# A change to a kernel

A Trainium2 kernel in raw Bass. Each change is traced through the code before it is run; then its result is given, and at the end why.

## The inputs

From the reference program:

~~~python
D_MODEL = 1024
BATCH = 1
SEQ = 1024
DEPTH = 1
DEC_BATCH = 8
DEC_SEQ = 1
PAST_LEN = 2048
PAGE_SIZE = 128
N_HEADS_NSA = 8
HEAD_DIM = 64
N_KV_HEADS = 2
GQA_GROUP = N_HEADS_NSA // N_KV_HEADS
CMP_BLOCK = 32
CMP_STRIDE = 16
CMP_HIDDEN = 256
SEL_BLOCK = 64
SEL_TOPK = 16
WINDOW = 512
N_BRANCH = 3
HG_HEADS = 4
HG_DK = 128
HG_DV = 128
HG_CHUNK = 32
NSA_WIDTH = N_HEADS_NSA * HEAD_DIM
HG_WIDTH = HG_HEADS * HG_DK
HG_VWIDTH = HG_HEADS * HG_DV
MIX_WIDTH = NSA_WIDTH + HG_VWIDTH
KV_WIDTH = 2 * N_KV_HEADS * HEAD_DIM
IN_SPLITS = (NSA_WIDTH, KV_WIDTH, KV_WIDTH, KV_WIDTH, N_BRANCH * N_HEADS_NSA,
             HG_WIDTH, HG_WIDTH, HG_VWIDTH, HG_VWIDTH)
IN_WIDTH = sum(IN_SPLITS)
D_FF = -(-8 * D_MODEL // (3 * 256)) * 256
D_PLE = 256
SEL_QBLOCK = 64
WIN_QBLOCK = 128
SCALE = HEAD_DIM ** -0.5
NEG_INF = -1e30
FORCED_SCORE = 1e9
EPS = 1e-6
kernel_name = "nsa_hgrn2_parallel_heads_decode_step"
~~~

The reference program's inputs, by name, type and shape:

~~~text
x_prompt: float32 [1, 1024, 1024]
x_sample: float32 [8, 1, 1024]
cache_kv_cmp: float32 [1, 160, 128, 2, 2, 64]
cache_kv_slc: float32 [1, 160, 128, 2, 2, 64]
state_kv_win: float32 [1, 8, 512, 2, 2, 64]
state_hgrn: float32 [1, 8, 4, 128, 128]
page_table: int32 [8, 16]
p_prompt: float32 [1, 1, 1024, 256]
p_sample: float32 [1, 8, 1, 256]
norm_mix: float32 [1, 1024]
w_in: float32 [1, 1024, 3352]
cmp_pos: float32 [1, 2, 32, 64]
cmp_w1: float32 [1, 2, 2048, 256]
cmp_w2: float32 [1, 2, 256, 64]
hg_lb: float32 [2, 512]
norm_nsa_out: float32 [1, 512]
norm_hg_out: float32 [1, 512]
w_out: float32 [1, 1024, 1024]
norm_ffn: float32 [1, 1024]
w_gate_up: float32 [1, 1024, 5632]
w_down: float32 [1, 2816, 1024]
norm_ple: float32 [1, 1024]
w_ple_gate: float32 [1, 1024, 1024]
w_ple_proj: float32 [1, 256, 1024]
norm_final: float32 [1024]
~~~

## The kernel

This version passes the check below. Parts that the changes do not touch are left out, as marked.

~~~python
from contextlib import ExitStack
import concourse.bass as bass
import concourse.mybir as mybir
from concourse.alu_op_type import AluOpType as ALU
import numpy as np
ACT = mybir.ActivationFunctionType
F32 = mybir.dt.float32
I32 = mybir.dt.int32
F32R = mybir.dt.float32r
AX = mybir.AxisListType
P = 128
SEQ, DEC = 1024, 8
T = SEQ + DEC
GROUPS = 3
G = T // GROUPS
DM, DFF, DPLE = 1024, 2816, 256
KC = DM // P
FC = DFF // P
PAGES, PAGE, POOL = 16, 128, 160
HEAD, KVH, GQA = 64, 2, 4
NSA, HG, HGH = 512, 512, 4
# ... lines 22 to 29 left out
TILES = [(i * P, min(P, T - i * P)) for i in range(9)]
# ... lines 31 to 34 left out
class Chain:
    def __init__(self, engine, semaphore, count=0):
        self.engine, self.semaphore, self.count = engine, semaphore, count
# ... lines 38 to 41 left out
class Tensors:
    def __init__(self, dram):
        self.dram = dram
class Overlay:
    def __init__(self, nc, start, size):
        self.nc, self.at, self.end = nc, start, start + size
    def __call__(self, name, shape, dtype=F32):
        tensor = self.nc.alloc_sbuf_tensor_at(name, shape, dtype, offset=self.at)
        self.at += 32 * -(-4 * int(np.prod(shape[1:])) // 32)
# ... lines 51 to 54 left out
    def sem(name):
        USED.append(stack.enter_context(nc.semaphore(name)))
        return USED[-1]
# ... lines 58 to 65 left out
def load_and_split(nc, m):
    with ExitStack() as stack:
        sem = phase(nc, stack)
        SLOTS = 4
        x = stack.enter_context(nc.sbuf_tensor("x_chunk", [P, SLOTS, T], F32))
        squares = stack.enter_context(nc.sbuf_tensor("x_squares", [P, 2, T], F32))
        constants_in, vectors_in = sem("constants_in"), sem("vectors_in")
        arrived = [sem(f"x_arrived{s}") for s in range(SLOTS)]
        high_ready, squared = sem("x_high_ready"), sem("x_squared")
# ... lines 75 to 80 stand in the diff
            sp.dma_start(m.vectors[:], m.dram["vectors"]).then_inc(vectors_in, 16)
            for c in range(KC):
                if c >= SLOTS:
                    sp.wait_ge(low_ready, c - SLOTS + 1)
                    sp.wait_ge(squared, c - SLOTS + 1)
                sp.dma_start(x[:, c % SLOTS], m.dram["x"][:, c]).then_inc(arrived[c % SLOTS], 16)
            pairs = ((m.identity, "identity"), (m.mean_weights, "mean_weights"), (m.intra_mask, "intra_mask"),
# ... lines 88 to 94 stand in the diff
            for c in range(KC):
                act.wait_ge(arrived[c % SLOTS], 16 * (c // SLOTS + 1))
                nc.scalar.activation(m.xn[0][:, c], x[:, c % SLOTS], ACT.Copy,
                                     scale=m.vectors[:, V_MIX + c:V_MIX + c + 1]).then_inc(high_ready, 1)
# ... lines 99 to 104 stand in the diff
            for c in range(KC):
                dve.wait_ge(high_ready, c + 1)
                nc.vector.scalar_tensor_tensor(out=m.xn[1][:, c], in0=x[:, c % SLOTS],
                                               scalar=m.vectors[:, V_MIX + c:V_MIX + c + 1],
                                               in1=m.xn[0][:, c].bitcast(F32), op0=ALU.mult,
                                               op1=ALU.subtract).then_inc(low_ready, 1)
                if c % 2 == 0:
# ... lines 112 to 117 stand in the diff
        @block.gpsimd
        def _(pool):
            nc.gpsimd.memset(odd_total[:], 0.0).then_inc(added[1], 1)
            for c in range(1, KC, 2):
                pool.wait_ge(squared, c + 1)
                pool.wait_ge(added[1], c // 2 + 1)
                nc.gpsimd.tensor_tensor(odd_total[:], odd_total[:], squares[:, 1], ALU.add).then_inc(added[1], 1)
class NormFactor:
    def __init__(self, nc, m, sem, name, banks):
        self.nc, self.m, self.banks = nc, m, banks
        self.mean_ready = sem(f"{name}_mean_ready")
        self.root_ready = sem(f"{name}_root_ready")
        self.ready = sem(f"{name}_factor_ready")
# ... lines 131 to 145 left out
def final_norm(nc, m):
    with ExitStack() as stack:
        sem = phase(nc, stack)
        result = stack.enter_context(nc.sbuf_tensor("result", [P, KC, T], F32))
# ... lines 150 to 159 left out
        def _(dve):
            factor.invert(dve)
            for c in range(KC):
                nc.vector.scalar_tensor_tensor(out=result[:, c], in0=m.h[:, c],
                                               scalar=m.vectors[:, V_FINAL + c:V_FINAL + c + 1],
                                               in1=m.scale[:], op0=ALU.mult, op1=ALU.mult).then_inc(normed, 1)
        @block.sync
        def _(sp):
            for c in range(KC):
                sp.wait_ge(normed, c + 1)
# ... lines 170 to 182 stand in the diff
        self.raw, self.high, self.low = buffers.raw, buffers.high, buffers.low
        self.arrived = [sem(f"{name}_arrived{s}") for s in range(2)]
        self.high_ready = [sem(f"{name}_high_ready{s}") for s in range(2)]
        self.ready = [sem(f"{name}_split_ready{s}") for s in range(2)]
        self.done = [sem(f"{name}_product_done{s}") for s in range(2)]
    def load_all(self, sp, turns):
        def load(weights, turn, s):
            sp.dma_start(self.raw[:, s, 0:weights.counts[s]], weights.source(turn, s)).then_inc(self.arrived[s], 16)
        for s in range(2):
            if self.primed:
                sp.sem_inc(self.arrived[s], 16)
            else:
                load(self.weights, 0, s)
        with sp.Fori(1, turns) as i:
            for s in range(2):
                sp.wait_ge(self.ready[s], i)
                load(self.weights, i, s)
        if self.following:
            for s in range(2):
                sp.wait_ge(self.ready[s], turns)
                load(self.following, 0, s)
            sp.wait_ge(self.arrived[1], 16 * (turns + 1))
    def make_high(self, act, turn, s, first=False, last=False):
        if first and self.primed and s == 0:
            act.sem_inc(self.high_ready[s], 1)
            return
        if last and (s == 1 or not self.following):
            return
        n = (self.following if last else self.weights).counts[s]
        act.wait_ge(self.arrived[s], turn * 16 + 16)
        if not first:
            act.wait_ge(self.done[s], turn * GROUPS)
        self.nc.scalar.activation(self.high[:, s, 0:n], self.raw[:, s, 0:n], ACT.Copy).then_inc(self.high_ready[s], 1)
    def make_low(self, dve, turn, s, first=False, last=False):
        if first and self.primed and s == 0:
            dve.sem_inc(self.ready[s], 1)
            return
        if last and (s == 1 or not self.following):
            return
        n = (self.following if last else self.weights).counts[s]
        dve.wait_ge(self.high_ready[s], turn + 1)
        self.nc.vector.tensor_tensor(self.low[:, s, 0:n], self.raw[:, s, 0:n], self.high[:, s, 0:n].bitcast(F32),
                                     ALU.subtract).then_inc(self.ready[s], 1)
    def product(self, out, s, source, g):
        high, low = source
        n = self.weights.counts[s]
        for k in range(n):
            self.nc.tensor.matmul(out, self.high[:, s, k], high[:, k, cols(g)], start=k == 0, stop=False)
            self.nc.tensor.matmul(out, self.high[:, s, k], low[:, k, cols(g)], start=False, stop=False)
            last = self.nc.tensor.matmul(out, self.low[:, s, k], high[:, k, cols(g)], start=False, stop=k == n - 1)
        return last.then_inc(self.done[s], 1)
def turns_but_last(engine, turns, work):
# ... lines 235 to 245 stand in the diff
        tokens_ready = sem(f"{name}_tokens_ready")
        finished = sem(f"{name}_finished")
        recurrence = DecodeRecurrence(nc, m, stack, sem) if decode else None
        block = stack.enter_context(nc.Block())
        turns = 2 * len(targets)
        @block.sync
# ... lines 252 to 278 left out
        def _(act):
# ... lines 280 to 286 left out
            for s in range(2):
                w.make_high(act, 0, s, first=True)
            if decode:
                for b in range(2):
                    recurrence.load(act, b)
            for c in range(4 * len(targets)):
                target, function = targets[c // 4]
                i, s = c // 2, c % 2
                if i + 1 < turns:
                    w.make_high(act, i + 1, s)
# ... lines 297 to 301 left out
                if decode:
                    recurrence.store(act, c)
                    if 1 <= c < DEC - 1:
                        recurrence.load(act, c + 1)
# ... lines 306 to 308 left out
        def _(dve):
            for s in range(2):
                dve.sem_inc(banks_free[s], GROUPS)
                w.make_low(dve, 0, s, first=True)
# ... lines 313 to 319 left out
            for c in range(4 * len(targets)):
# ... lines 321 to 329 left out
                if i + 1 < turns:
                    w.make_low(dve, i + 1, s)
def lower_bound(nc, m):
    with ExitStack() as stack:
        sem = phase(nc, stack)
# ... lines 335 to 340 left out
        def _(dve):
            step = Chain(dve, step_done)
            step(nc.vector.tensor_tensor(top, a0, a1, ALU.max))
            step(nc.vector.tensor_tensor(shifted[:, 0:4], a0, top, ALU.subtract))
            step(nc.vector.tensor_tensor(shifted[:, 4:8], a1, top, ALU.subtract))
# ... lines 346 to 354 left out
def project_tokens(nc, m, name, groups, keys=(), stores=None):
    with ExitStack() as stack:
        sem = phase(nc, stack)
        raw = stack.enter_context(nc.sbuf_tensor(f"{name}_raw", [P, 2, 512], F32))
        high = stack.enter_context(nc.sbuf_tensor(f"{name}_high", [P, KC, 512], F32R))
        low = stack.enter_context(nc.sbuf_tensor(f"{name}_low", [P, KC, 512], F32R))
        arrived = [sem(f"{name}_arrived{s}") for s in range(2)]
        high_ready = sem(f"{name}_high_ready")
# ... lines 363 to 369 left out
        def _(sp):
            n = 0
            for target, start, width in groups:
                for k in range(KC):
                    if n >= 2:
                        sp.wait_ge(low_ready, n - 1)
                    sp.dma_start(raw[:, n % 2, 0:width],
                                 m.dram["w_token"][:, k, start:start + width]).then_inc(arrived[n % 2], 16)
# ... lines 378 to 384 left out
        def _(pe):
            n = 0
            for group, (target, start, width) in enumerate(groups):
                for i, (first, count) in enumerate(TILES):
# ... lines 389 to 392 left out
                    for k in range(KC):
                        if i == 0:
                            pe.wait_ge(low_ready, group * KC + k + 1)
                        nc.tensor.matmul(out, m.xn[0][:, k, tokens], high[:, k, 0:width], start=k == 0, stop=False)
                        nc.tensor.matmul(out, m.xn[0][:, k, tokens], low[:, k, 0:width], start=False, stop=False)
                        last = nc.tensor.matmul(out, m.xn[1][:, k, tokens], high[:, k, 0:width],
                                                start=False, stop=k == KC - 1)
# ... lines 400 to 414 left out
        def _(dve):
            def make_low(group, k, width):
                n = group * KC + k
                dve.wait_ge(high_ready, n + 1)
                nc.vector.tensor_tensor(low[:, k, 0:width], raw[:, n % 2, 0:width], high[:, k, 0:width].bitcast(F32),
                                        ALU.subtract).then_inc(low_ready, 1)
            n = 0
            for group, (target, start, width) in enumerate(groups):
                for k in range(KC):
                    make_low(group, k, width)
# ... lines 425 to 430 left out
        def _(act):
            n = 0
            for group, (target, start, width) in enumerate(groups):
                if group:
                    act.wait_ge(tile_done, 9 * group)
                for k in range(KC):
                    act.wait_ge(arrived[n % 2], 16 * (n // 2 + 1))
                    nc.scalar.activation(high[:, k, 0:width], raw[:, n % 2, 0:width], ACT.Copy).then_inc(high_ready, 1)
                    n += 1
            step = 0
            for _, keys_t in keys:
                for first, count in ((0, 512), (512, 512), (1024, DEC)):
                    act.wait_ge(turned, step + 1)
                    nc.scalar.activation(keys_t[:, first:first + count], m.bank[6 + step % 2][:, 0:count],
                                         ACT.Copy).then_inc(keys_kept, 1)
                    step += 1
def store_rows(m):
    def stores(sp, kept):
        def store(target, source):
            sp.dma_start(target, source).then_inc(m.rows_stored, 16)
# ... lines 451 to 460 left out
def hgrn_prompt(nc, m):
    with ExitStack() as stack:
        sem = phase(nc, stack)
        def sb(name, shape):
            return stack.enter_context(nc.sbuf_tensor(name, shape, F32))
        W = HGH * P
# ... lines 467 to 469 left out
        decay = sb("chunk_decay", [P, 2, HGH, 4])
        key = sb("hgrn_key", [P, W])
        q_dec, k_inv, k_last = sb("q_dec", [P, 2, HGH, P]), sb("k_inv", [P, HGH, P]), sb("k_last", [P, HGH, P])
        k_rows, values = sb("k_last_rows", [P, 2, HGH, P]), sb("hgrn_values", [P, 2, HGH, P])
        weights = sb("intra_weights", [P, 2, HGH, P])
        state = sb("hgrn_state", [P, 2, HGH, P])
# ... lines 476 to 485 left out
        scores_done = sem("intra_scores_done")
        rows_turned = sem("k_rows_turned")
        rows_kept = sem("k_rows_kept")
        weights_ready = sem("intra_weights_ready")
        update_done = sem("state_update_done")
        state_ready = sem("state_ready")
# ... lines 492 to 497 stand in the diff
            return ap.rearrange("p (h t) -> p h t", h=HGH)
        def window(ap, n):
            return ap[:, :, bass.ds(n * P, P)]
        def over_tiles(engine, work):
            with engine.Fori(0, QT // 2 - 1) as i:
                work(i * 2, 0, 2)
# ... lines 504 to 507 left out
        def _(act):
            act.sem_inc(out_kept, 2)
            act.wait_ge(forget_done, HGH)
            def log(n):
                nc.scalar.activation(heads(logf[:]), window(m.forget, n), ACT.Ln).then_inc(log_ready, 1)
            def factors(n, q, more):
# ... lines 514 to 521 left out
                nc.scalar.activation(k_rows[:, q].rearrange("p h t -> p (h t)"), bank_rows[:], ACT.Copy).then_inc(rows_kept, 1)
                if more:
                    act.wait_ge(k_last_ready, n + 1)
                    log(n + 1)
            def work(n, q, more):
                if more:
                    factors(n + 1, 1 - q, more > 1)
                act.wait_ge(out_done, n + 3)
                nc.scalar.activation(m.v_hg[:, bass.ds(n, 1), :].rearrange("p a f -> p (a f)"), bank_out[q][:],
                                     ACT.Copy).then_inc(out_kept, 1)
# ... lines 532 to 537 stand in the diff
                pool.wait_ge(out_done, n + 1)
                nc.gpsimd.tensor_copy(values[:, q].rearrange("p h t -> p (h t)"),
                                      m.v_hg[:, bass.ds(n, 1), :].rearrange("p a f -> p (a f)")).then_inc(values_ready, 1)
            over_tiles(pool, work)
        @block.vector
        def _(dve):
            nc.vector.memset(state[:, 0], 0.0).then_inc(state_ready, 1)
# ... lines 545 to 547 left out
            for h in range(HGH):
                nc.vector.tensor_scalar(m.forget[:, h], m.forget[:, h], m.lower[:, 4 + h:5 + h],
                                        m.lower[:, h:h + 1], ALU.mult, ALU.add).then_inc(forget_done, 1)
            dve.wait_ge(forget_done, HGH)
            dve.wait_ge(prepared, 2)
            nc.vector.tensor_copy(m.decode_forget[:], m.forget[:, :, SEQ:T])
            nc.vector.tensor_copy(m.decode_q[:], m.q_b[:, :, SEQ:T])
            def cumulate(n):
# ... lines 556 to 560 left out
                nc.vector.tensor_tensor(diff[:].rearrange("p (c s) -> p c s", s=BLOCK32),
                                        c4[:, :, BLOCK32 - 1:BLOCK32].to_broadcast([P, W // BLOCK32, BLOCK32]), c4,
                                        ALU.subtract).then_inc(diff_ready, 1)
# ... lines 564 to 571 left out
            def mask(n, q):
                dve.wait_ge(scores_done, n + 1)
                nc.vector.tensor_tensor(weights[:, q], bank_scores[:].rearrange("p (h t) -> p h t", h=HGH),
                                        m.intra_mask[:].rearrange("p (a t) -> p a t", a=1).to_broadcast([P, HGH, P]),
                                        ALU.mult).then_inc(weights_ready, 1)
            def step(n, q, j):
                dve.wait_ge(update_done, n * 4 + (j + 1))
                dve.wait_ge(state_ready, n * 4 + (j + 1))
                for h in range(HGH):
# ... lines 581 to 589 left out
                    multiply(n + 1, 1 - q)
                step(n, q, 1)
                step(n, q, 2)
                if more:
                    mask(n + 1, 1 - q)
                step(n, q, 3)
            cumulate(0)
# ... lines 597 to 602 stand in the diff
            pe.sem_inc(rows_turned, 1)
            def scores(n, q):
                pe.wait_ge(factors_ready, n + 1)
                for h in range(HGH):
                    last = nc.tensor.matmul(bank_scores[:, h * P:(h + 1) * P], k_inv[:, h], q_dec[:, q, h],
                                            start=True, stop=True)
                last.then_inc(scores_done, 1)
            def turn(n):
                pe.wait_ge(k_last_ready, n + 1)
                for h in range(HGH):
                    last = nc.tensor.transpose(bank_rows[:, h * P:(h + 1) * P], k_last[:, h], m.identity[:])
                last.then_inc(rows_turned, 1)
            def inside(n, q):
# ... lines 616 to 618 left out
                for h in range(HGH):
                    nc.tensor.matmul(bank_out[q][:, h * P:(h + 1) * P], weights[:, q, h], values[:, q, h],
                                     start=h == 0, stop=False, skip_group_check=True)
                pe.wait_ge(rows_kept, n + 1)
            def step(n, q, j):
                rows = slice(j * BLOCK32, (j + 1) * BLOCK32)
                pe.wait_ge(state_ready, n * 4 + max(j, 1))
                for h in range(HGH):
# ... lines 627 to 630 left out
                for h in range(HGH):
                    last = nc.tensor.matmul(bank_out[q][rows, h * P:(h + 1) * P], q_dec[:, q, h, rows],
                                            state[:, j % 2, h], start=False, stop=h == HGH - 1,
# ... lines 634 to 641 left out
                step(n, q, 2)
                if more:
                    turn(n + 1)
                step(n, q, 3).then_inc(out_done, 1)
            scores(0, 0)
            turn(0)
# ... lines 648 to 653 stand in the diff
class DecodeRecurrence:
    def __init__(self, nc, m, stack, sem):
        def sb(name, shape):
            return stack.enter_context(nc.sbuf_tensor(name, shape, F32))
        self.nc, self.m = nc, m
        self.state = sb("decode_state", [P, 2, HGH, P])
        self.outer = sb("decode_outer", [P, HGH, P])
        self.key = sb("decode_key", [P, HGH, DEC])
        self.queries = sb("decode_queries", [P, HGH, DEC, DEC])
        self.query, self.pick = sb("decode_query", [P, 2, HGH, DEC]), sb("decode_pick", [DEC, 2, P])
        self.zeros = sb("decode_zeros", [P, DEC])
        self.loaded = [sem(f"decode_state_loaded{s}") for s in range(2)]
        self.stored = [sem(f"decode_state_stored{s}") for s in range(2)]
        self.prepared = sem("decode_prepared")
        self.staged = sem("decode_staged")
        self.values_spread = sem("decode_values_spread")
        self.outer_ready = sem("decode_outer_ready")
        self.updated = sem("decode_state_updated")
        self.state_read = sem("decode_state_read")
        self.out_done = sem("decode_recurrence_out_done")
        self.kept = sem("decode_out_kept")
        self.bank_values, self.bank_out = m.bank[6], m.bank[7]
    def load(self, act, b):
        if b >= 2:
            act.wait_ge(self.stored[b % 2], 16 * (b // 2))
            act.wait_ge(self.state_read, b - 1)
        act.dma_start(self.state[:, b % 2],
                      self.m.dram["state_hgrn"][b].rearrange("h k v -> k h v")).then_inc(self.loaded[b % 2], 16)
# ... lines 682 to 685 left out
    def finish(self, act):
# ... lines 687 to 689 left out
        self.nc.scalar.activation(self.m.v_hg[0:DEC, 8], self.bank_out[0:DEC], ACT.Copy).then_inc(self.kept, 1)
# ... lines 691 to 704 left out
    def update(self, dve, b):
# ... lines 706 to 709 left out
        for h in range(HGH):
# ... lines 711 to 714 left out
        dve.wait_ge(self.loaded[b % 2], 16 * (b // 2 + 1))
        for h in range(HGH):
# ... lines 717 to 720 left out
    def add_nothing(self, pe, first):
        pe.wait_ge(self.prepared, 1)
        for h in range(HGH):
# ... lines 724 to 731 left out
    def read(self, pe, b, s):
        pe.wait_ge(self.updated, b + 1)
        for h in range(HGH):
# ... lines 735 to 740 left out
def compress(nc, m, prompt):
    with ExitStack() as stack:
        sem = phase(nc, stack)
# ... lines 744 to 749 left out
        def sb(name, shape):
            return stack.enter_context(nc.sbuf_tensor(f"{tag}_{name}", shape, F32))
# ... lines 752 to 756 left out
        high = sb("high_half", [P, KVH, n_half + 1])
        before = sb("hidden_before", [P, 2, KVH, n_half])
# ... lines 759 to 844 left out
        def _(dve):
            nc.vector.memset(high[:], 0.0).then_inc(zeroed, 1)
# ... lines 847 to 855 left out
            def work(n, slot):
                for u in range(UNITS):
                    dve.wait_ge(high_kept, n * UNITS + u + 1)
                    for k in range(KVH):
                        low = m.bank[u][:, 0:width].rearrange("p (a k n) -> p a k n", a=pages, k=KVH)[:, :, k]
                        last = nc.vector.tensor_tensor(
                            before[:, u % 2, k].rearrange("p (a n) -> p a n", a=pages), low,
                            high[:, k, 1:n_half + 1].rearrange("p (a n) -> p a n", a=pages), ALU.add)
# ... lines 864 to 866 left out
        def _(act):
            act.sem_inc(blocks_kept, 2)
            act.wait_ge(zeroed, 3 if prompt else 1)
            def work(n, slot):
                for u in range(UNITS):
                    act.wait_ge(product_done, n * UNITS + u + 1)
                    for k in range(KVH):
                        part = m.bank[u][:, 256:256 + width].rearrange("p (a k n) -> p a k n", a=pages, k=KVH)[:, :, k]
                        last = nc.scalar.activation(high[:, k, 0:n_half].rearrange("p (a n) -> p a n", a=pages), part,
                                                    ACT.Copy)
# ... lines 877 to 882 left out
                nc.scalar.activation(target, m.bank[4][:, 0:n_half], ACT.Copy).then_inc(blocks_kept, 1)
                act.wait_ge(blocks_done, n * 2 + 2)
                target = m.vc_prompt[0:n_half] if prompt else m.vc_cache[:, bass.ds(n, 1)].rearrange("p a n -> p (a n)")
                nc.scalar.activation(target, m.bank[5][0:n_half, 0:P], ACT.Copy).then_inc(blocks_kept, 1)
            over_sequences(act, work)
def prepare_attention(nc, m):
    with ExitStack() as stack:
        sem = phase(nc, stack)
# ... lines 891 to 894 left out
        def _(sp):
            for target, source in zip(m.masks, ("causal_add", "window_add", "cmp_add", "cmp_keep")):
                sp.dma_start(target[:], m.dram[source]).then_inc(masks_in, 16)
# ... lines 898 to 910 left out
def load_pages(sp, m, cache, b, slot, arrived):
    with sp.Fori(0, PAGES // 2) as p:
        for h in range(2):
            page = sp.value_load(m.table[0:1, bass.ds(2 * p + (b * PAGES + h), 1)], min_val=0, max_val=POOL - 1)
            sp.dma_start(slot[:, bass.ds(p, 1), h * P:(h + 1) * P].rearrange("p a f -> p (a f)"),
                         cache[bass.ds(page, 1)].rearrange("a p f -> p (a f)")).then_inc(arrived, 16)
def prompt_attention(nc, m, part, cache):
    with ExitStack() as stack:
        make = phase(nc, stack)
        def sem(name):
            return make(f"{name}{part}")
        def sb(name, shape):
            return stack.enter_context(nc.sbuf_tensor(f"{name}{part}", shape, F32))
        def over(name, shape):
            return work(f"{name}{part}", shape)
# ... lines 926 to 929 left out
        query = over("query_pair", [P, KVH, SEQ])
        probs = over("probs", [P, 2, SEQ])
        probs_t = over("probs_turned", [P, 2, QT, P])
        out = over("out_pair", [P, QT, KVH, HEAD])
# ... lines 934 to 1029 left out
        def _(act):
            def copy(to, source):
                return nc.scalar.activation(to, source, ACT.Copy)
# ... lines 1033 to 1151 left out
def decode_scores(nc, m):
    with ExitStack() as stack:
        sem = phase(nc, stack)
        def sb(name, shape, dtype=F32):
            return stack.enter_context(nc.sbuf_tensor(name, shape, dtype))
        R = ROWS
        WINDOW_SLOTS = 4
        over = m.over_work()
        last_slot = over("last_key_slot", [P, PAGES // 2, 2 * P])
        window = over("window_keys", [P, WINDOW_SLOTS, WINDOW])
        slc, win = over("slc_scores", [R, KEYS + 1]), over("win_scores", [R, WINDOW + 1])
# ... lines 1163 to 1242 left out
        def _(act):
# ... lines 1244 to 1250 left out
            nc.scalar.activation(m.slc_t[:, 0:8].rearrange("p t r -> p (t r)"), m.bank[0], ACT.Copy).then_inc(turned_kept, 1)
        @block.vector
        def _(dve):
            step = Chain(dve, step_done)
            step(nc.vector.memset(query[:], 0.0))
            for k in range(KVH):
                half = slice(k * HEAD, (k + 1) * HEAD)
                flat = query[half].rearrange("p b r -> p (b r)")
                for g in range(GQA):
                    at = k * GQA + g
                    last = nc.vector.tensor_copy(flat[:, at:at + (DEC - 1) * 72 + 1:72], m.q_a[half, g, SEQ:T])
# ... lines 1262 to 1322 left out
def decode_values(nc, m):
    with ExitStack() as stack:
        sem = phase(nc, stack)
        over = m.over_work()
        last_slot = over("last_value_slot", [P, PAGES // 2, 2 * P])
        window = over("window_values", [P, DEC, WINDOW])
        HEADS = KVH * GQA
        out = stack.enter_context(nc.sbuf_tensor("decode_out", [HEADS, DEC, HEAD], F32))
# ... lines 1331 to 1334 left out
        squares = stack.enter_context(nc.sbuf_tensor("prompt_row_squares", [P, 2, 512], F32))
# ... lines 1336 to 1398 left out
def norm_recurrent(nc, m):
    with ExitStack() as stack:
        sem = phase(nc, stack)
        squares = stack.enter_context(nc.sbuf_tensor("head_squares", [P, 2, 512], F32))
        sums = stack.enter_context(nc.sbuf_tensor("head_sums", [P, 9, HGH], F32))
# ... lines 1404 to 1410 left out
        position = stack.enter_context(nc.sbuf_tensor("position_products", [P, 2, HID], F32))
# ... lines 1412 to 1414 left out
        def _(sp):
# ... lines 1416 to 1419 left out
            for target, source in ((m.w2_k, "cmp_w2_k"), (m.w2_v, "cmp_w2_v")):
                sp.dma_start(target[:], m.dram[source]).then_inc(m.weights_in, 16)
# ... lines 1422 to 1427 left out
        def _(act):
            act.wait_ge(clear, 1)
            for i, (first, count) in enumerate(TILES):
                if i >= 2:
                    act.wait_ge(summed, i - 1)
                for h in range(HGH):
# ... lines 1434 to 1441 left out
        def _(dve):
# ... lines 1443 to 1461 left out
            def scale(i):
                count = TILES[i][1]
                v = m.v_hg[0:count, i].rearrange("p (h d) -> p h d", h=HGH)
                nc.vector.tensor_tensor(v, v, sums[0:count, i].rearrange("p (h a) -> p h a", a=1)
                                        .to_broadcast([count, HGH, P]), ALU.mult).then_inc(scaled, 1)
# ... lines 1467 to 1495 left out
def mix_features(nc, m):
    with ExitStack() as stack:
        sem = phase(nc, stack)
        squares = stack.enter_context(nc.sbuf_tensor("row_squares", [DEC, 512], F32))
        sums = m.row_sums[0:DEC, QT:QT + 1]
        tile = stack.enter_context(nc.sbuf_tensor("mix_tile", [P, 3, 4, P], F32))
        high_ready, low_ready = sem("mix_high_ready"), sem("mix_low_ready")
# ... lines 1503 to 1511 left out
        def _(act):
# ... lines 1513 to 1516 left out
            def high(i):
                first, count = TILES[i]
                act.wait_ge(kept, i + 1)
                nc.scalar.activation(m.xn[0][:, 0:4, first:first + count], tile[:, i % 3, :, 0:count],
                                     ACT.Copy).then_inc(high_ready, 1)
            nc.scalar.activation(m.xn[0][:, 4, :], m.gate_b[:, 0], ACT.Copy).then_inc(gated_high, 1)
            for i, (first, count) in enumerate(TILES):
# ... lines 1524 to 1526 left out
                for c in range(4):
                    last = nc.scalar.activation(tile[:, i % 3, c, 0:count], m.bank[i % 2][:, c * P:c * P + count],
                                                ACT.Copy, scale=m.vectors[:, V_NSA + c:V_NSA + c + 1])
                last.then_inc(kept, 1)
                if i >= 1:
                    high(i - 1)
                if i in (2, 4, 6):
                    c = i // 2
                    nc.scalar.activation(m.xn[0][:, 4 + c, :], m.gate_b[:, c], ACT.Copy).then_inc(gated_high, 1)
            high(8)
        @block.vector
        def _(dve):
# ... lines 1539 to 1542 left out
            for i, (first, count) in enumerate(TILES):
                dve.wait_ge(high_ready, i + 1)
                nc.vector.tensor_tensor(m.xn[1][:, 0:4, first:first + count], tile[:, i % 3, :, 0:count],
                                        m.xn[0][:, 0:4, first:first + count].bitcast(F32), ALU.subtract).then_inc(low_ready, 1)
                if i in (1, 3, 5, 7):
                    c = i // 2
                    dve.wait_ge(gated_high, c + 1)
                    nc.vector.tensor_tensor(m.xn[1][:, 4 + c, :], m.gate_b[:, c], m.xn[0][:, 4 + c, :].bitcast(F32),
                                            ALU.subtract).then_inc(gated_low, 1)
# ... lines 1552 to 1562 left out
class NextNorm:
    def __init__(self, nc, m, squares, sem, name, gain=None, target=None):
        self.nc, self.m, self.gain, self.target = nc, m, gain, target
        self.squares = squares
        self.high_ready, self.low_ready = sem(f"{name}_next_high_ready"), sem(f"{name}_next_low_ready")
        self.squared, self.added = sem(f"{name}_squared"), sem(f"{name}_added")
# ... lines 1569 to 1573 left out
    def on_scalar(self, act, c, g):
        h = self.at(self.m.h, c, g)
        if self.target:
            self.nc.scalar.activation(self.at(self.target[0], c, g), h, ACT.Copy,
                                      scale=self.m.vectors[:, bass.ds(c + self.gain, 1)]).then_inc(self.high_ready, 1)
        self.nc.scalar.activation(self.squares[:, g], h, ACT.Square).then_inc(self.squared, 1)
    def on_vector(self, dve, c, g):
        done = c * GROUPS + (g + 1)
        if self.target:
            dve.wait_ge(self.high_ready, done)
            self.nc.vector.scalar_tensor_tensor(
# ... lines 1585 to 1587 left out
                op1=ALU.subtract).then_inc(self.low_ready, 1)
# ... lines 1589 to 1591 left out
def add_linear(nc, m, name, weights, source, primed=False, following=None, load=False, norm=None):
    with ExitStack() as stack:
        sem = phase(nc, stack)
        w = SplitWeights(nc, sem, name, m.buffers, weights, primed, following)
        following_norm = None
        if norm:
            squares = stack.enter_context(nc.sbuf_tensor(f"{name}_squares", [P, GROUPS, G], F32))
# ... lines 1599 to 1602 left out
        turns = KC // 2
# ... lines 1604 to 1607 left out
        def _(pe):
            with pe.Fori(0, turns) as i:
                for s in range(2):
                    pe.wait_ge(w.ready[s], i + 1)
                    for g in range(GROUPS):
                        pe.wait_ge(banks_free[s], i * GROUPS + (g + 1))
                        w.product(m.bank[3 * s + g][:, 0:G], s, source, g)
        @block.scalar
        def _(act):
            if load:
                act.dma_start(m.h[:], m.dram["x"]).then_inc(residual_in, 16)
            for s in range(2):
                w.make_high(act, 0, s, first=True)
            def work(i, last):
                for s in range(2):
                    w.make_high(act, i + 1, s, last=last)
# ... lines 1624 to 1629 left out
        def _(dve):
            if following_norm:
                following_norm.clear(dve)
            for s in range(2):
                dve.sem_inc(banks_free[s], GROUPS)
                w.make_low(dve, 0, s, first=True)
            if load:
                dve.wait_ge(residual_in, 16)
            def work(i, last):
                for s in range(2):
# ... lines 1640 to 1643 left out
                    w.make_low(dve, i + 1, s, last=last)
# ... lines 1645 to 1648 left out
def gated_pair(nc, m, name, weights, sources, turns, function, finish, primed=False, following=None, norm_second=True,
               first_part=True, embedding=False, final=False):
    with ExitStack() as stack:
        sem = phase(nc, stack)
        w = SplitWeights(nc, sem, name, m.buffers, weights, primed, following)
        active = stack.enter_context(nc.sbuf_tensor(f"{name}_active", [P, GROUPS, G], F32))
        result = stack.enter_context(nc.sbuf_tensor(f"{name}_result", [P, GROUPS, G], F32))
# ... lines 1656 to 1687 left out
        def _(act):
            for s in range(2):
                w.make_high(act, 0, s, first=True)
            if first_part:
                factor.root(act)
            if embedding:
                act.wait_ge(embedding_in, 16)
                nc.scalar.activation(m.p_in[0][:], m.p_raw[:], ACT.Copy).then_inc(embedding_high, 1)
            def work(i, last):
                w.make_high(act, i + 1, 0, last=last)
# ... lines 1698 to 1700 left out
                for g in range(GROUPS):
                    if finish.high is not None:
                        act.wait_ge(multiplied, (i + 1) * GROUPS + (g + 1))
                        nc.scalar.activation(finish.high(i, g), result[:, g], ACT.Copy).then_inc(high_kept, 1)
                w.make_high(act, i + 1, 1, last=last)
# ... lines 1706 to 1711 left out
        def _(dve):
            dve.sem_inc(multiplied, GROUPS)
            for s in range(2):
                w.make_low(dve, 0, s, first=True)
            if first_part:
                factor.invert(dve)
            if embedding:
                dve.wait_ge(embedding_high, 1)
                nc.vector.tensor_tensor(m.p_in[1][:], m.p_raw[:], m.p_in[0][:].bitcast(F32),
                                        ALU.subtract).then_inc(embedding_ready, 1)
            if final:
                next_norm.clear(dve)
            def work(i, last):
# ... lines 1725 to 1728 left out
                w.make_low(dve, i + 1, 0, last=last)
# ... lines 1730 to 1734 left out
                for g in range(GROUPS):
# ... lines 1736 to 1740 left out
                    if finish.high is not None:
                        dve.wait_ge(high_kept, i * GROUPS + (g + 1))
                        nc.vector.tensor_tensor(finish.low(i, g), result[:, g], finish.high(i, g).bitcast(F32),
                                                ALU.subtract).then_inc(finished, 1)
# ... lines 1745 to 1748 left out
                w.make_low(dve, i + 1, 1, last=last)
# ... lines 1750 to 1753 left out
class SplitInto:
    def __init__(self, high=None, low=None):
        self.high, self.low = high, low
PARTS = ((0, 8), (8, 8), (16, 6))
def out_weights(m):
    return Weights(lambda i, s: m.dram["w_out"][i * 2 + s], (KC, KC))
def gate_up_weights(m, part):
    first, _ = PARTS[part]
    return Weights(lambda i, s: m.dram["w_gate_up"][i + first, :, s * KC:(s + 1) * KC], (KC, KC))
def down_weights(m, part):
    first, count = PARTS[part]
    return Weights(lambda i, s: m.dram["w_down"][i * 2 + s, :, first:first + count], (count, count))
def ple_weights(m):
    counts = (KC, DPLE // P)
    return Weights(lambda i, s: m.dram["w_ple"][i, :, s * KC:s * KC + counts[s]], counts)
def feed_forward(nc, m):
    def place(tensor):
        return lambda i, g: tensor[:, bass.ds(i, 1), cols(g)].rearrange("p a t -> p (a t)")
    for n, (first, count) in enumerate(PARTS):
        down = down_weights(m, n)
        last = n + 1 == len(PARTS)
        gated_pair(nc, m, f"ffn{n}", gate_up_weights(m, n), (m.normed, m.normed), count, ACT.Silu,
                   SplitInto(place(m.xn[0]), place(m.xn[1])), primed=True, following=down, first_part=n == 0)
        following = ple_weights(m) if last else gate_up_weights(m, n + 1)
        add_linear(nc, m, f"down{n}", down, m.xn, primed=True, following=following,
# ... lines 1779 to 1781 left out
def gated_embedding(nc, m):
    gated_pair(nc, m, "ple", ple_weights(m), (m.normed, m.p_in), KC, ACT.Sigmoid, SplitInto(), primed=True,
               norm_second=False, embedding=True, final=True)
def layer(nc, d):
    m = Tensors(d)
    with ExitStack() as stack:
        def sb(name, shape, dtype=F32):
            return stack.enter_context(nc.sbuf_tensor(name, shape, dtype))
# ... lines 1790 to 1799 left out
        m.table = sb("table", [1, DEC * PAGES], I32)
        start = -(-nc.sbuf_base // 32) * 32
        m.xn = (sb("xn_high", [P, KC, T], F32R), sb("xn_low", [P, KC, T], F32R))
        m.over_xn = lambda: Overlay(nc, start, 2 * 4 * KC * T)
        mixers(nc, m, d, start)
        m.h = sb("h", [P, KC, T])
        m.total, m.scale = sb("square_total", [P, T]), sb("token_factor", [P, T])
# ... lines 1807 to 1813 stand in the diff
            over = m.over_xn()
            m.p_in = (over("p_high", [P, DPLE // P, T], F32R), over("p_low", [P, DPLE // P, T], F32R))
            m.p_raw = over("p_raw", [P, DPLE // P, T])
            m.last_squares = over("last_squares", [P, GROUPS, G])
            gated_embedding(nc, m)
        final_norm(nc, m)
def mixers(nc, m, d, start):
    with ExitStack() as stack:
        def sb(name, shape, dtype=F32):
# ... lines 1823 to 1830 stand in the diff
        load_and_split(nc, m)
        lower_bound(nc, m)
        with ExitStack() as recurrent:
            m.q_b = recurrent.enter_context(nc.sbuf_tensor("q_b", [P, 4, T], F32))
            m.forget = recurrent.enter_context(nc.sbuf_tensor("forget", [P, 4, T], F32))
            project_features(nc, m, "recurrent", 0, ((m.q_b, ACT.Silu), (m.forget, ACT.Sigmoid)), norm=True)
            project_tokens(nc, m, "values", ((m.v_hg, 792, 512),))
            hgrn_prompt(nc, m)
        m.gate_b = sb("gate_b", [P, 4, T])
        m.q_a = sb("q_a", [P, 4, T])
        m.k_slc = sb("k_slc_t", [P, T])
        m.k_win = sb("k_win_t", [P, T])
# ... lines 1843 to 1850 left out
        with ExitStack() as compression:
            def csb(name, shape):
                return compression.enter_context(nc.sbuf_tensor(name, shape, F32))
# ... lines 1854 to 1871 left out
        behind = Overlay(nc, start + 7 * 4 * SEQ, 2 * 4 * KC * T - 7 * 4 * SEQ)
# ... lines 1873 to 1875 left out
        with ExitStack() as attention:
            def asb(name, shape):
                return attention.enter_context(nc.sbuf_tensor(name, shape, F32))
# ... lines 1879 to 1888 left out
def constants():
# ... lines 1890 to 1892 left out
    c["identity"] = np.eye(P, dtype=f)
    c["mean_weights"] = np.full((P, P), 1.0 / DM, f)
    c["intra_mask"] = ((s // BLOCK32 == t // BLOCK32) & (s <= t)).astype(f)
    c["row_pick"] = np.repeat(np.eye(DEC, dtype=f)[:, :, None], P, axis=2)
# ... lines 1897 to 1908 left out
def columns(v):
    return v.reshape(-1, P).T
def weight_chunks(w, order=None):
    k, n = w.shape
    return np.ascontiguousarray(w.reshape(k // P, P, n // P, P).transpose(2, 1, 0, 3))
def laid_out(i):
    a = {}
    x = np.concatenate([i["x_prompt"][0], i["x_sample"][:, 0]])
    a["x"] = np.ascontiguousarray(x.T.reshape(KC, P, T).transpose(1, 0, 2))
# ... lines 1918 to 1921 left out
    a["w_feature"] = weight_chunks(np.concatenate([qb, fb, qa, gb], axis=1))
    gate = gate.reshape(DM, 3, KVH * GQA)[:, [1, 2, 0]].transpose(0, 2, 1).reshape(DM, 24)
    token = np.concatenate([kvc, kvs, kvw, gate, vb], axis=1)
    a["w_token"] = np.ascontiguousarray(token.reshape(KC, P, -1).transpose(1, 0, 2))
# ... lines 1926 to 1940 left out
    a["p"] = np.ascontiguousarray(p.T.reshape(DPLE // P, P, T).transpose(1, 0, 2))
# ... lines 1942 to 1960 left out
OUTPUTS = {
    "out_cmp_p": (SEQ, 256), "out_slc_p": (SEQ, 256), "out_win_p": (WINDOW, 256), "out_hgrn_p": (HGH, P, P),
    "out_cmp_s": (DEC, 256), "out_slc_s": (DEC, 256), "out_win_s": (DEC, WINDOW, 256),
    "out_hgrn_s": (DEC, HGH, P, P), "out_y": (P, KC, T),
}
SCRATCH = {"gate_rows": (DEC, 8, 3), "o_rows": (KVH * GQA, DEC * HEAD)}
def kernel(**inputs):
# ... lines 1968 to 1972 left out
    for name, a in laid_out({k: np.asarray(v) for k, v in inputs.items()}).items():
        arrays["in_" + name] = np.ascontiguousarray(a)
        handles[name] = nc.dram_tensor("in_" + name, a.shape, mybir.dt.from_np(a.dtype), kind="ExternalInput").ap()
    for name, shape in OUTPUTS.items():
        handles[name] = nc.dram_tensor(name, shape, F32, kind="ExternalOutput").ap()
    for name, shape in SCRATCH.items():
        handles[name] = nc.dram_tensor(name, shape, F32, kind="Internal").ap()
    layer(nc, handles)
    r = run_bass_kernel_spmd(nc, [arrays], core_ids=[0]).results[0]
    y = r["out_y"].transpose(1, 0, 2).reshape(DM, T).T
# ... lines 1983 to 1990 left out
~~~

## The check

Each version is built for the chip and then run in the instruction-level simulator with its race detector on. The run must end, and the outputs must be finite and agree with the reference within bounds. A version can fail by a data race, a semaphore race, a deadlock, NaN or inf, wrong values, a read of memory that it has not written, or a refusal by the build. The simulator fills memory that was never written with NaN and refuses most reads of bytes that still belong to an earlier tile.

## Change 1, to the kernel above

~~~diff
--- before.py
+++ after.py
@@ -75,6 +75,7 @@
         low_ready = sem("x_low_ready")
         odd_total = stack.enter_context(nc.sbuf_tensor("x_odd_total", [P, T], F32))
         added = [sem("x_even_added"), sem("x_odd_added")]
+        following = FirstWeights(nc, sem, m.buffers, feature_weights(m, 0))
         block = stack.enter_context(nc.Block())
         @block.sync
         def _(sp):
@@ -88,7 +89,9 @@
                      (m.row_pick, "row_pick"))
             for target, source in pairs:
                 sp.dma_start(target[:], m.dram[source]).then_inc(constants_in, 16)
+            following.load(sp)
             sp.wait_ge(constants_in, 16 * len(pairs))
+            following.loaded(sp)
         @block.scalar
         def _(act):
             act.wait_ge(vectors_in, 16)
@@ -99,6 +102,7 @@
                 if c >= 2:
                     act.wait_ge(added[c % 2], c // 2 + 1)
                 nc.scalar.activation(squares[:, c % 2], x[:, c % SLOTS], ACT.Square).then_inc(squared, 1)
+            following.make_high(act)
         @block.vector
         def _(dve):
             nc.vector.memset(m.total[:], 0.0).then_inc(added[0], 1)
@@ -112,6 +116,7 @@
                     dve.wait_ge(squared, c + 1)
                     dve.wait_ge(added[0], c // 2 + 1)
                     nc.vector.tensor_tensor(m.total[:], m.total[:], squares[:, 0], ALU.add).then_inc(added[0], 1)
+            following.make_low(dve)
             dve.wait_ge(added[0], KC // 2 + 1)
             dve.wait_ge(added[1], KC // 2 + 1)
             nc.vector.tensor_tensor(m.total[:], m.total[:], odd_total[:], ALU.add)
@@ -170,13 +175,34 @@
                 sp.dma_start(m.dram["out_y"][:, c], result[:, c]).then_inc(stored, 16)
             sp.wait_ge(stored, 16 * KC)
 class SplitBuffers:
-    def __init__(self, nc, stack, name, most):
-        self.raw = stack.enter_context(nc.sbuf_tensor(f"{name}_raw", [P, 2, most, P], F32))
-        self.high = stack.enter_context(nc.sbuf_tensor(f"{name}_high", [P, 2, most, P], F32R))
-        self.low = stack.enter_context(nc.sbuf_tensor(f"{name}_low", [P, 2, most, P], F32R))
+    def __init__(self, place, name, most):
+        self.raw = place(f"{name}_raw", [P, 2, most, P], F32)
+        self.high = place(f"{name}_high", [P, 2, most, P], F32R)
+        self.low = place(f"{name}_low", [P, 2, most, P], F32R)
 class Weights:
     def __init__(self, source, counts):
         self.source, self.counts = source, counts
+class FirstWeights:
+    def __init__(self, nc, sem, buffers, weights):
+        self.nc, self.buffers, self.weights = nc, buffers, weights
+        self.arrived = [sem(f"first_weights_arrived{s}") for s in range(2)]
+        self.high_ready = sem("first_weights_high_ready")
+    def load(self, sp):
+        for s in range(2):
+            n = self.weights.counts[s]
+            sp.dma_start(self.buffers.raw[:, s, 0:n], self.weights.source(0, s)).then_inc(self.arrived[s], 16)
+    def loaded(self, sp):
+        sp.wait_ge(self.arrived[1], 16)
+    def make_high(self, act):
+        n = self.weights.counts[0]
+        act.wait_ge(self.arrived[0], 16)
+        self.nc.scalar.activation(self.buffers.high[:, 0, 0:n], self.buffers.raw[:, 0, 0:n],
+                                  ACT.Copy).then_inc(self.high_ready, 1)
+    def make_low(self, dve):
+        n = self.weights.counts[0]
+        dve.wait_ge(self.high_ready, 1)
+        self.nc.vector.tensor_tensor(self.buffers.low[:, 0, 0:n], self.buffers.raw[:, 0, 0:n],
+                                     self.buffers.high[:, 0, 0:n].bitcast(F32), ALU.subtract)
 class SplitWeights:
     def __init__(self, nc, sem, name, buffers, weights, primed=False, following=None):
         self.nc, self.weights, self.primed, self.following = nc, weights, primed, following
@@ -235,11 +261,12 @@
     with engine.Fori(0, turns - 1) as i:
         work(i, False)
     work(turns - 1, True)
+def feature_weights(m, first):
+    return Weights(lambda i, s: m.dram["w_feature"][i * 2 + (first + s)], (KC, KC))
 def project_features(nc, m, name, first, targets, norm=False, decode=False):
     with ExitStack() as stack:
         sem = phase(nc, stack)
-        w = SplitWeights(nc, sem, name, SplitBuffers(nc, stack, name, KC),
-                         Weights(lambda i, s: m.dram["w_feature"][i * 2 + (first + s)], (KC, KC)))
+        w = SplitWeights(nc, sem, name, m.buffers, feature_weights(m, first), primed=True)
         banks_free = [sem(f"{name}_banks_free{s}") for s in range(2)]
         factor = NormFactor(nc, m, sem, name, (m.bank[6], m.bank[7], m.bank[5]))
         tokens_mean, tokens_root = sem(f"{name}_tokens_mean"), sem(f"{name}_tokens_root")
@@ -492,6 +519,7 @@
         out_done = sem("hgrn_out_done")
         out_kept = sem("hgrn_out_kept")
         stored = sem("hgrn_state_stored")
+        following = FirstWeights(nc, sem, m.buffers, feature_weights(m, 8))
         block = stack.enter_context(nc.Block())
         bank_scores, bank_rows, bank_out, bank_update = m.bank[0], m.bank[1], (m.bank[2], m.bank[5]), (m.bank[3], m.bank[4])
         def heads(ap):
@@ -532,6 +560,7 @@
             log(0)
             factors(0, 0, True)
             over_tiles(act, work)
+            following.make_high(act)
         @block.gpsimd
         def _(pool):
             def work(n, q, more):
@@ -597,6 +626,7 @@
             multiply(0, 0)
             mask(0, 0)
             over_tiles(dve, work)
+            following.make_low(dve)
         @block.tensor
         def _(pe):
             pe.sem_inc(out_done, 2)
@@ -648,6 +678,8 @@
             over_tiles(pe, work)
         @block.sync
         def _(sp):
+            following.load(sp)
+            following.loaded(sp)
             sp.wait_ge(state_ready, QT * 4 + 1)
             sp.dma_start(m.dram["out_hgrn_p"].rearrange("h k v -> k h v"), state[:, 0]).then_inc(stored, 16)
             sp.wait_ge(stored, 16)
@@ -1807,7 +1839,8 @@
         with ExitStack() as dense:
             m.normed = tuple(dense.enter_context(nc.sbuf_tensor(f"normed_{part}", [P, KC, T], F32R))
                              for part in ("high", "low"))
-            m.buffers = SplitBuffers(nc, dense, "dense", KC)
+            m.buffers = SplitBuffers(lambda name, shape, dtype: dense.enter_context(nc.sbuf_tensor(name, shape, dtype)),
+                                     "dense", KC)
             add_linear(nc, m, "out", out_weights(m), m.xn, following=gate_up_weights(m, 0), load=True,
                        norm=(V_FFN, m.normed))
             feed_forward(nc, m)
@@ -1823,8 +1856,9 @@
             return stack.enter_context(nc.sbuf_tensor(name, shape, dtype))
         m.v_hg = sb("v_hg", [P, 9, 512])
         m.rows_stored = phase(nc, stack)("rows_stored")
-        size = 32 * (2 * T * 4 // 32 + 2) + 2 * 4 * HGH * DEC
+        size = 32 * (2 * T * 4 // 32 + 2) + 2 * 4 * HGH * DEC + 3 * 4 * 2 * KC * P
         over = Overlay(nc, nc.sbuf_top // 32 * 32 - size, size)
+        m.buffers = SplitBuffers(over, "features", KC)
         m.total, m.scale = over("x_square_total", [P, T]), over("x_token_factor", [P, T])
         m.token_scale = over("x_token_factor_rows", [P, 9])
         m.decode_q, m.decode_forget = over("decode_q_b", [P, HGH, DEC]), over("decode_forget", [P, HGH, DEC])
~~~

### Trace

1. The hunks in order.
 - load_and_split creates `FirstWeights` (three semaphores). SP gains two DMAs and a wait, ACT one copy, DVE one subtract.
 - `SplitBuffers` takes a `place` callable. `FirstWeights` is new.
 - `feature_weights` is new. project_features now uses `m.buffers` with `primed=True`.
 - hgrn_prompt creates `FirstWeights` for first chunk 8. ACT and DVE get their work after `over_tiles`; SP loads first.
 - layer passes a lambda for the dense buffers.
 - mixers enlarges the top overlay and places the `features` buffers first in it.

2. Overlay bytes. Each buffer is [P, 2, 8, 128] at 4 bytes, so 8192 bytes per partition and 24576 for three. The added term `3 * 4 * 2 * KC * P` is 12 * 2 * 8 * 128 = 24576. Each step `32 * -(-8192 // 32)` is exactly 8192, with no padding. `start` drops by 24576, the buffers take exactly that, and `m.total`, `m.scale`, `m.token_scale`, `m.decode_q` and `m.decode_forget` keep their old addresses. `Overlay.__call__` accepts (name, shape, dtype), so `place(...)` fits, and the dense lambda takes the same three arguments. Names `features_raw` and `dense_raw` differ.

3. Does the lower-growing stack now reach the buffers while they are live? xn takes 2 * 8 * 1032 * 4 = 66048 bytes, `v_hg` 18432, `q_b` plus `forget` 33024: 117504 above the constants. load_and_split lacks the last two and adds 16512 + 8256 + 4128. The values projection adds 4096 + 16384 + 16384 = 36864, about 154 KB in decimal. The printed hgrn tensors are 128 + 2048 + 4096 + 2048 + 2048 + 4096 + 4096 + 4096 + 4096 = 26752, plus a few left out. The Trainium skill's SBUF page gives about 208 KiB usable, 212992 bytes. With some 33 KB at the top, about 179 KB remains below, so these phases stay clear by a wide margin. Constants in lines 1790 to 1799 are left out, but the printed ones are small.

4. The second project_features call stands in left-out lines 1843 to 1850. It used to put 24576 bytes on its stack plus the old overlay; it now has them in the overlay, so its peak is unchanged. Whether a token projection stands between hgrn_prompt and that call is not printed. Later tenants of the region after that call meet dead buffers only, and `m.buffers` is rebound in layer before its next use.

5. First preload. SP issues `raw[:, 0, 0:8]` and `raw[:, 1, 0:8]` with `arrived[0]` and `arrived[1]`, one semaphore per DMA. Is either left in flight at the phase's end? ACT waits `arrived[0] >= 16`; SP's `loaded` waits `arrived[1] >= 16`. The Trainium skill's DMA page says only the full 16 means the data has landed; both reach it. Closed.

6. Queue cycles in load_and_split. SP's x loads wait on `low_ready` and `squared`, which ACT and DVE raise in loops that precede the added instructions. The weight DMAs follow every x DMA. ACT's `make_high` stands after its loop, waiting only on SP. DVE's `make_low` waits `high_ready >= 1`, a fresh semaphore in `FirstWeights`, then runs on to the `added` waits fed by Pool and itself. Pool waits only on ACT and itself. No cycle. The similarly named `x_high_ready` is another object.

7. The subtract writes `buffers.low[:, 0]` without an increment. Is a reader unordered? The reader is PE in a later phase's block. The neighbouring passing add into `m.total` also ends without an increment and is read in a later phase. The new write is earlier on DVE than that add, and the block boundary separates the phases. Operands are SBUF, `high` is produced by ACT to F32R, and `bitcast(F32)` supplies the subtract: legal for ACT and DVE.

8. Primed turn 0, s=0. SP does `sem_inc(arrived[0], 16)`, ACT `sem_inc(high_ready[0], 1)`, DVE `sem_inc(ready[0], 1)`. PE sees `ready[0] = 1` and uses high and low slot 0, filled by the preload. For s=1, SP increments `arrived[1]` to 16; ACT waits 16, copies `raw[:, 1]`, preloaded and landed; DVE subtracts and raises `ready[1]` to 1. No slot lacks a writer.

9. Turn 1, s=0. SP waits `ready[0] >= 1` and overwrites `raw[:, 0]`. Both preload readers of that raw slot ended in the earlier block. `arrived[0]` goes 16 to 32; ACT waits 32 and `done[0] >= 3`, so the high slot is released by three products. DVE waits `high_ready[0] >= 2`. ACT's increments are 1, then 2, both from ACT; no wait for 1 remains on slot 0.

10. Last turn: `turns = 4`. SP's `Fori(1, 4)` loads turns 1, 2, 3. ACT waits for turn 3: `arrived >= 64`, reached by 16 + 3 * 16; `done >= 9`, reached after turns 0 to 2. With `following=None` the tail is skipped. Chunks for first=0 are 0 to 7; for first=8, 8 to 15. Preloads take `source(0, s)`, chunks 0 and 1, then 8 and 9, which match.

11. Second preload in hgrn_prompt. SP starts it at once. Does anything still use the buffers? Their last readers were in the `recurrent` features phase, and the values phase has its own `values_raw`, `values_high`, `values_low`. ACT copies after all tiles and DVE subtracts after all tiles. PE, Pool and DVE loop waits precede DVE's new wait, and ACT has no later instruction that DVE's tiles need. SP then waits `state_ready >= 33`, raised in DVE's loop. No cycle.

12. A further question is the reused semaphore names `first_weights_arrived0`, `first_weights_arrived1` and `first_weights_high_ready` in two phases. Each is entered on a phase's own stack and left at its end, and listed in USED by `sem`. Three extra per phase is small. Clearing is in left-out lines 58 to 65 and covers the semaphores listed in USED; no call of it is printed. Nothing printed shows a conflict; whether the builder minds an equal name is unknown.

13. Are the buffers created before `FirstWeights` uses `m.buffers`? `m.buffers` is set in mixers before `load_and_split(nc, m)`. `feature_weights` is a module function resolved at call time. Closed.

14. Weighing: every preloaded byte has a writer and a completed wait, counts agree over all turns, and queues have no cycle. The riskiest access is ACT's read of `raw[:, 1]` in the primed phase, closed by `sp.wait_ge(self.arrived[1], 16)` at the preload. Residual doubt is the unprinted order after hgrn_prompt and the repeated names. The forecast is a pass.

Verdict before the run: it passes the check (chance of passing: 81 in 100).

### Result

The version passed the check.

## Why change 1 passed

A near version read memory that it had not written, or went out of bounds:

~~~text
RuntimeError: Attempt to read data for sbuf tensor x_token_factor_rows_51 (id: 18) accessed memory that's potentially conflicting with
  - kv_low (line 387, 
~~~

From that version to this one:

~~~diff
--- before.py
+++ after.py
@@ -1859,7 +1859,7 @@
         size = 32 * (2 * T * 4 // 32 + 2) + 2 * 4 * HGH * DEC + 3 * 4 * 2 * KC * P
         over = Overlay(nc, nc.sbuf_top // 32 * 32 - size, size)
+        m.buffers = SplitBuffers(over, "features", KC)
         m.total, m.scale = over("x_square_total", [P, T]), over("x_token_factor", [P, T])
         m.token_scale = over("x_token_factor_rows", [P, 9])
-        m.buffers = SplitBuffers(over, "features", KC)
         m.decode_q, m.decode_forget = over("decode_q_b", [P, HGH, DEC]), over("decode_forget", [P, HGH, DEC])
         load_and_split(nc, m)
~~~

The change could most easily have broken in the placement at the top of SBUF. `Overlay` only hands out fixed offsets and reserves nothing, so stack tensors of a later phase may grow into its range.

The added term `3 * 4 * 2 * KC * P` is 24576 bytes and lowers the overlay's start by that much. Here `m.buffers = SplitBuffers(over, "features", KC)` comes first and takes exactly those 24576 bytes. `m.total`, `m.scale`, `m.token_scale`, `m.decode_q` and `m.decode_forget` therefore keep their former addresses.

The near version placed the buffers after `m.token_scale`. That left `x_token_factor_rows`, together with `m.total` and `m.scale`, 24576 bytes lower, while the decode pair stayed put. Its message names a read of `x_token_factor_rows_51` against `kv_low`, which fits one of the 16384-byte tensors of `project_tokens` overlaying the factor rows while they were still needed. The call that makes `kv_low` is not printed, so the exact overlap cannot be added up. In the passing order that reach likely meets at most `features` bytes that are no longer needed.

The rule comes from the code and the message: data with a long life must stay above every later phase's stack top up to its last reader, and the short-lived buffers take the low end of the overlay.

On a chip. No chip run of this version is shown, and a pass in the simulator leaves that open.

The trace in hindsight. The forecast was right. Step 2 decided it: the buffers take exactly the added 24576 bytes and the five other tensors "keep their old addresses". Step 4 adds that tenants after the second call meet "dead buffers only", but no step says that the order of the lines is what protects `m.token_scale`.

Step 14 is false in "The riskiest access is ACT's read of `raw[:, 1]`": the near version failed on the overlay's order with the preload lines the same.

The recounted byte sums and semaphore values hold. Steps 3, 4 and 12 leaned on left-out lines. The pass settles, for the simulator, the repeated semaphore names and the unprinted order between `hgrn_prompt` and the second feature projection.

To carry over. When a downward-extended overlay at the top of SBUF gains new buffers, list each overlay tensor's address before and after and its last reader. Check that the newly claimed low addresses go to tensors that are dead before later stack allocations reach them.
